# A change to a kernel

A Trainium2 kernel in Tile for eight cores. Each change is traced through the code before it is run; then its result is given, and at the end why.

## The inputs

From the reference program:

~~~python
D_MODEL = 2048
BATCH = 1
SEQ = 512
DEPTH = 1
D_CONV = D_MODEL // 2
CONV_WIDTH = 31
D_POOL = D_MODEL // 2
POOL_WINDOWS = (2, 4, 8, 16)
N_POOL_GROUPS = len(POOL_WINDOWS)
POOL_GROUP_DIM = D_POOL // N_POOL_GROUPS
N_BRANCHES = 2
D_IN_PROJ = 2 * D_CONV + D_POOL + N_BRANCHES * D_MODEL
D_FF = 5632
FFN_CONV_WIDTH = 3
PLE_DIM = 256
EPS = 1e-6
kernel_name = "hybrid_conformer_pool_gated_block"
_drawn_inputs = setup_float32
def setup_float32(seed: int = 0) -> dict:
    key = jax.random.key(0)
    ks = jax.random.split(key, 32)
    nrm = lambda k, shape, scale: jax.random.normal(k, shape, jnp.float32) * scale
    gain = lambda k, n: 1.0 + 0.01 * jax.random.normal(k, (n,), jnp.float32)
    return {
        "x": nrm(ks[0], (BATCH, SEQ, D_MODEL), 1.0),
        "p": nrm(ks[1], (DEPTH, BATCH, SEQ, PLE_DIM), 1.0),
        "mix_pre_g": gain(ks[2], D_MODEL),
        "w_in": nrm(ks[3], (D_MODEL, D_IN_PROJ), D_MODEL ** -0.5),
        "conv_a_w": nrm(ks[4], (CONV_WIDTH, D_CONV), CONV_WIDTH ** -0.5),
        "conv_a_b": nrm(ks[5], (D_CONV,), 0.01),
        "ln_a_g": gain(ks[6], D_CONV),
        "ln_a_b": nrm(ks[7], (D_CONV,), 0.01),
        "w_a_out": nrm(ks[8], (D_CONV, D_MODEL), D_CONV ** -0.5),
        "pool_w": nrm(ks[9], (N_POOL_GROUPS, POOL_GROUP_DIM, POOL_GROUP_DIM), POOL_GROUP_DIM ** -0.5),
        "pool_scale": 1.0 + 0.1 * jax.random.normal(ks[10], (D_POOL,), jnp.float32),
        "w_b_out": nrm(ks[11], (D_POOL, D_MODEL), D_POOL ** -0.5),
        "w_o": nrm(ks[12], (D_MODEL, D_MODEL), D_MODEL ** -0.5),
        "mix_post_g": gain(ks[13], D_MODEL),
        "ffn_pre_g": gain(ks[14], D_MODEL),
        "w_up": nrm(ks[15], (D_MODEL, 2 * D_FF), D_MODEL ** -0.5),
        "conv_f_w": nrm(ks[16], (FFN_CONV_WIDTH, 2 * D_FF), FFN_CONV_WIDTH ** -0.5),
        "conv_f_b": nrm(ks[17], (2 * D_FF,), 0.01),
        "w_down": nrm(ks[18], (D_FF, D_MODEL), D_FF ** -0.5),
        "ffn_post_g": gain(ks[19], D_MODEL),
        "w_ple": nrm(ks[20], (PLE_DIM, D_MODEL), PLE_DIM ** -0.5),
        "w_ple_gate": nrm(ks[21], (D_MODEL, D_MODEL), D_MODEL ** -0.5),
        "ple_post_g": gain(ks[22], D_MODEL),
    }
def setup_float32(seed=0):
    import zlib
    import numpy as np
    out = dict(_drawn_inputs(seed))
    spreads = {}
    factors = {'mix_pre_g': 6.708,
     'conv_a_b': 23.226,
     'ln_a_g': 46.657,
     'ln_a_b': 49.544,
     'mix_post_g': 30.668,
     'ffn_pre_g': 36.441,
     'conv_f_b': 37.076,
     'ffn_post_g': 173.955,
     'ple_post_g': 200.0}
    for name, (base, spread) in spreads.items():
        noise = np.random.default_rng([zlib.crc32(name.encode()), seed]).standard_normal(out[name].shape)
        drawn = base * np.exp(spread * noise) if base else spread * noise
        out[name] = __import__('jax').numpy.asarray(drawn.astype(out[name].dtype))
    for name, factor in factors.items():
        out[name] = (out[name] * factor).astype(out[name].dtype)
    return out
def setup_inputs():
    return {k: jnp.asarray(v).astype(jnp.bfloat16) for k, v in setup_float32(0).items()}
~~~

## The kernel

This version passes the check below.

~~~python
from concourse import bass, mybir
from concourse.libnrt import logical_to_physical_core_id
from concourse.masks import make_identity
from concourse.replica_groups import get_dma_mask_from_physical
G8 = [list(range(8))]
BF = mybir.dt.bfloat16
F32 = mybir.dt.float32
F16 = mybir.dt.float16
I32 = mybir.dt.int32
ALU = mybir.AluOpType
AF = mybir.ActivationFunctionType
AX = mybir.AxisListType
EPS = 1e-6
KB = 1024
ALL = ("core_a", "core_b", "hbm")
def input_shard_spec():
    return {
        "conv_a_w": (None, ALL),
        "conv_a_b": (ALL,),
        "ln_a_g": (ALL,),
        "ln_a_b": (ALL,),
        "w_a_out": (None, ALL),
        "w_b_out": (None, ALL),
        "w_o": (ALL, None),
        "w_down": (ALL, None),
    }
def kernel(tc, ins, outs):
    nc = tc.nc
    out = outs[0][0]
    x = ins["x"][0]
    pin = ins["p"][0, 0]
    ds = bass.ds
    pid = nc.sync.partition_id()
    pid_v = nc.vector.partition_id()
    from contextlib import ExitStack
    es = ExitStack()
    cst = es.enter_context(tc.sbuf_pool(name="cst", bufs=1))
    ar = es.enter_context(tc.sbuf_pool(name="arena", bufs=1))
    agp = es.enter_context(tc.sbuf_pool(name="agp", bufs=1))
    wk = es.enter_context(tc.sbuf_pool(name="wk", bufs=2))
    psm = es.enter_context(tc.psum_pool(name="psm", bufs=7))
    pss = es.enter_context(tc.psum_pool(name="pss", bufs=1))
    def at(name, shape, off, dt=BF, **kw):
        return ar.tile(shape, dt, name=name, offset=int(off * KB), **kw)
    xt = at("xt", [128, 4, 2048], 0)
    hT = at("hT", [128, 16, 512], 50, F16)
    win_ag = at("win_ag", [128, 16, 128], 16)
    win_av = at("win_av", [128, 16, 128], 20)
    win_b = at("win_b", [128, 16, 128], 24)
    win_ga = at("win_ga", [128, 16, 256], 66)
    win_gb = at("win_gb", [128, 16, 256], 74)
    dg = at("dg", [128, 31, 32], 82)
    pg = at("pg", [128, 16, 32], 84)
    cv = at("cv", [128, 4, 512], 85, F16)
    pv = at("pv", [128, 4, 512], 105, F16)
    poolw = at("poolw", [128, 8, 256], 90)
    wb = at("wb", [128, 8, 256], 94)
    pwT = at("pwT", [128, 8, 256], 98)
    wa = at("wa", [128, 8, 256], 126)
    Wp = at("Wp", [128, 8, 256], 130)
    wo = at("wo", [128, 2, 2048], 134)
    sgt = at("sgt", [128, 2, 4, 256], 142, F16)
    E = mybir.EngineType
    es.enter_context(tc.manual_schedule(engines={E.PE, E.DVE, E.Activation, E.SP, E.Pool}))
    w_in = ins["w_in"]
    def win_load(t, base, wd):
        nc.sync.dma_start(out=t[:], in_=w_in[:, ds(pid * wd + base, wd)].rearrange("(j p) c -> p j c", p=128))
    prmA = cst.tile([16, 128], BF, name="prmA")
    prmB = cst.tile([57, 128], BF, name="prmB")
    prmC = cst.tile([44, 128], BF, name="prmC")
    def x_load(m):
        nc.sync.dma_start(out=xt[:, m, :], in_=x[m * 128:(m + 1) * 128, :])
    nc.scalar.dma_start(out=prmA[:], in_=ins["mix_pre_g"].rearrange("(r c) -> r c", c=128))
    for m in range(4):
        x_load(m)
    xo, pot, gb_ = [], [], []
    cfw = ins["conv_f_w"]
    cfb = ins["conv_f_b"]
    def gain(nm):
        t = cst.tile([128, 512], BF, name=nm)
        gb_.append(t)
        for q in range(4):
            d = nc.sync.dma_start(out=t[q * 32:(q + 1) * 32, :], in_=ins[nm][q * 512:(q + 1) * 512].partition_broadcast(32))
            if "h20" in sends:
                after(d, sends["h20"])
            yield
    def small_loads():
        for s in range(2):
            for k in range(3):
                nc.sync.dma_start(
                    out=prmC[s * 15 + k * 5:s * 15 + k * 5 + 5, :],
                    in_=cfw[k, ds(pid * 704 + s * 5632, 640)].rearrange("(r c) -> r c", c=128))
                yield
            nc.sync.dma_start(
                out=prmC[40:43, s * 64:(s + 1) * 64], in_=cfw[:, ds(pid * 704 + (s * 5632 + 640), 64)])
            yield
            nc.sync.dma_start(
                out=prmC[30 + s * 5:35 + s * 5, :],
                in_=cfb[ds(pid * 704 + s * 5632, 640)].rearrange("(r c) -> r c", c=128))
            yield
            nc.sync.dma_start(
                out=prmC[43:44, s * 64:(s + 1) * 64],
                in_=cfb[ds(pid * 704 + (s * 5632 + 640), 64)].unsqueeze(0))
            yield
        for h in range(2):
            t = cst.tile([128, 512], BF, name=f"xo{h}")
            xo.append(t)
            for q in range(4):
                nc.sync.dma_start(out=t[q * 32:(q + 1) * 32, :], in_=x[ds(pid * 32 + h * 256, 32), q * 512:(q + 1) * 512])
                yield
        yield from gain("mix_post_g")
    sends = {}
    small = small_loads()
    def some(n=3):
        for _ in range(n):
            next(small, None)
    for i in range(2):
        nc.sync.dma_start(
            out=win_ag[:, 8 * i:8 * i + 8, :],
            in_=w_in[i * 1024:(i + 1) * 1024, ds(pid * 128 + 1024, 128)].rearrange("(j p) c -> p j c", p=128))
    win_load(win_av, 0, 128)
    some()
    win_load(win_b, 2048, 128)
    some()
    onesf = cst.tile([128, 128], F32, name="onesf")
    nc.gpsimd.memset(onesf[:], 1.0)
    warm = cst.tile([1, 1], F32, name="warm")
    nc.scalar.activation(warm[:], onesf[0:1, 0:1], AF.Sigmoid)
    nc.scalar.dma_start(out=prmB[0:16, :], in_=ins["ffn_pre_g"].rearrange("(r c) -> r c", c=128))
    nc.scalar.dma_start(out=prmB[16:47, :], in_=ins["conv_a_w"][:, :])
    nc.scalar.dma_start(out=prmB[47:48, :], in_=ins["ln_a_g"][:].unsqueeze(0))
    nc.scalar.dma_start(out=prmB[48:49, :], in_=ins["ln_a_b"][:].unsqueeze(0))
    nc.scalar.dma_start(out=prmB[49:57, :], in_=ins["pool_scale"].rearrange("(r c) -> r c", c=128))
    cab = cst.tile([1, 128], BF, name="cab")
    nc.scalar.dma_start(out=cab[:], in_=ins["conv_a_b"][:].unsqueeze(0))
    win_load(win_ga, 3072, 256)
    some()
    win_load(win_gb, 5120, 256)
    some()
    nc.sync.dma_start(out=poolw[:], in_=ins["pool_w"].rearrange("g (h p) d -> p (g h) d", p=128))
    some()
    nc.sync.dma_start(out=wb[:], in_=ins["w_b_out"].rearrange("(j p) c -> p j c", p=128))
    some()
    nc.sync.dma_start(out=wa[:], in_=ins["w_a_out"].rearrange("(j p) c -> p j c", p=128))
    some(99)
    def wo_load(k):
        return nc.sync.dma_start(out=wo[:, k, :], in_=ins["w_o"][k * 128:(k + 1) * 128, :])
    w_up = ins["w_up"]
    wup = [ar.tile([128, 4, 1408], BF, name=f"wup{kq}", offset=o * KB) for kq, o in enumerate((0, 16, 28, 39))]
    def wup_load(kq, s):
        return nc.sync.dma_start(
            out=wup[kq][:, :, s * 704:(s + 1) * 704],
            in_=w_up[kq * 512:(kq + 1) * 512, ds(pid * 704 + s * 5632, 704)].rearrange("(j p) c -> p j c", p=128))
    for i in range(2):
        wup_load(2, i)
    identf = cst.tile([128, 128], F32, name="identf")
    make_identity(nc, identf[:])
    ident = cst.tile([128, 128], BF, name="ident")
    nc.vector.tensor_copy(ident[:], identf[:])
    ident16 = cst.tile([128, 128], F16, name="ident16")
    nc.vector.tensor_copy(ident16[:], identf[:])
    sel = cst.tile([128, 2, 32], BF, name="sel")
    nc.gpsimd.memset(sel[:], 0.0)
    base16 = cst.tile([128, 16], F32, name="base16")
    nc.vector.reduce_sum(base16[:], identf[:].rearrange("p (r a) -> p a r", a=16), axis=AX.X)
    for m in range(2):
        nc.vector.tensor_copy(sel[:, m, m * 16:(m + 1) * 16], base16[:])
    base32 = cst.tile([128, 32], F32, name="base32")
    nc.vector.reduce_sum(base32[:], identf[:].rearrange("p (q t) -> p t q", t=32), axis=AX.X)
    comb = cst.tile([128, 4, 32], F32, name="comb")
    nc.vector.tensor_scalar(comb[:], base32[:].unsqueeze(1).to_broadcast([128, 4, 32]), 1.0 / 2048, None, ALU.mult)
    onesb = cst.tile([1, 128], BF, name="onesb")
    nc.gpsimd.memset(onesb[:], 1.0)
    b32h = cst.tile([128, 32], F16, name="b32h")
    nc.vector.tensor_copy(b32h[:], base32[:])
    ctab = cst.tile([128, 8, 16], F32, name="ctab")
    etab = cst.tile([128, 8, 16], F32, name="etab")
    nc.gpsimd.memset(ctab[:], 0.0)
    nc.gpsimd.memset(etab[:], 1.0)
    for g in range(4):
        w = 2 ** (g + 1)
        nc.gpsimd.memset(ctab[:, 2 * g:2 * g + 2, 0:w], 1.0 / w)
        nc.gpsimd.memset(ctab[:, 2 * g:2 * g + 2, 0:1], 1.0 / w - 1.0)
        for t in range(w - 1):
            nc.gpsimd.memset(etab[:, 2 * g:2 * g + 2, t:t + 1], float(w) / (t + 1))
    cj = cst.tile([128, 16], F32, name="cj")
    ej = cst.tile([128, 16], F32, name="ej")
    nc.vector.tensor_copy(cj[:], ctab[:].rearrange("p a b -> p (a b)")[:, ds(pid_v * 16, 16)])
    nc.vector.tensor_copy(ej[:], etab[:].rearrange("p a b -> p (a b)")[:, ds(pid_v * 16, 16)])
    mhalf = cst.tile([128, 4], F32, name="mhalf")
    nc.gpsimd.memset(mhalf[:], -0.5)
    def rsqrt_of(src, n, tag):
        ms = wk.tile([128, n], F32, name="ms" + tag)
        nc.vector.tensor_scalar(ms[:], src, EPS, None, ALU.add)
        r = wk.tile([128, n], F32, name="rs" + tag)
        nc.gpsimd.tensor_tensor(r[:], ms[:], mhalf[:, 0:n], ALU.pow)
        return r[:]
    def drain(gen):
        for _ in gen:
            pass
    def after(d, prev):
        tc.add_manual_dep(d.ins, prev.ins.name, mybir.DependencyInfo(mybir.DependencyClass.Sync, mybir.DependencyReason.DATA), reason="dma turn")
    class Exchange:
        def __init__(self, name, **dsts):
            self.dsts, self.keys = dsts, list(dsts)
            self.cm = tc.collective(replica_groups=G8, shared_outs=list(dsts.values()), sems=len(dsts), stream=name)
            self.cc = self.cm.__enter__()
        def send(self, key, src, **pattern):
            recv, dst = self.cc.sems[self.keys.index(key)], self.dsts[key]
            inc = self.cc.remote_dma_broadcast_einops(dst, src, remote_sem=recv, **pattern)
            sends[key] = self.cc.last_trigger
            self.cc.wait_inc(recv, inc, acquire=[dst])
        def gather(self, key, src):
            self.send(key, src, repeat="R p f -> S p R f")
        def alltoall(self, key, src):
            self.send(key, src, rearrange="R (S a) f -> S (R a) f")
        def close(self):
            self.cm.__exit__(None, None, None)
    sta = cst.tile([128, 8, 8], F32, name="sta")
    pall = agp.tile([128, 8, 512], F16, name="pall", offset=0)
    sal = agp.tile([128, 8, 512], F16, name="sal", offset=8 * KB)
    sall = [sal[:, 4 * h:4 * h + 4, :].rearrange("p r (s f) -> p (r s) f", s=2) for h in range(2)]
    mixer = Exchange("mixer", stats=sta[:], pld=pall[:], silu0=sall[0], silu1=sall[1])
    pA = psm.tile([128, 16], BF, name="mm")
    nc.tensor.transpose(pA[:], prmA[:], ident[0:16, 0:16])
    gT = cst.tile([128, 16], F32, name="gT")
    nc.vector.tensor_copy(gT[:], pA[:])
    junk = at("junk", [128, 2048], 102)
    junkv = at("junkv", [128, 2048], 106)
    ssx = cst.tile([128, 4], F32, name="ssx")
    for m in range(4):
        hs = slice(m * 128, (m + 1) * 128)
        na = 7 if m == 3 else 6
        for j0, n, on_act in ((16 - na, na, True), (0, 8, False), (8, 8 - na, False)):
            tp = psm.tile([128, n, 128], BF, name="mm")
            for i in range(n):
                nc.tensor.transpose(tp[:, i, :], xt[:, m, (j0 + i) * 128:(j0 + i + 1) * 128], ident[:])
            if on_act:
                for i in range(n):
                    nc.scalar.activation(hT[:, j0 + i, hs], tp[:, i, :], AF.Copy, scale=gT[:, j0 + i:j0 + i + 1])
            else:
                nc.vector.tensor_tensor(
                    hT[:, j0:j0 + n, hs], tp[:], gT[:, j0:j0 + n].unsqueeze(2).to_broadcast([128, n, 128]), ALU.mult)
    for m in range(4):
        if m % 2 == 0:
            nc.scalar.activation(junk[:], xt[:, m, :], AF.Square, accum_out=ssx[:, m:m + 1])
        else:
            nc.vector.scalar_tensor_tensor(junkv[:], xt[:, m, :], 1.0, xt[:, m, :], ALU.mult, ALU.mult, accum_out=ssx[:, m:m + 1])
    msx = cst.tile([128, 4], F32, name="msx")
    nc.vector.tensor_scalar(msx[:], ssx[:], 1.0 / 2048, None, ALU.mult)
    rx = rsqrt_of(msx[:], 4, "x")
    rdiag = at("rdiag", [128, 4, 128], 118, F32)
    for m in range(4):
        nc.vector.tensor_scalar(rdiag[:, m, :], identf[:], rx[:, m:m + 1], None, ALU.mult)
    def proj(wt, c0):
        ps = psm.tile([128, 512], F32, name="mm")
        for k in range(16):
            nc.tensor.matmul(ps[:], wt[:, k, c0:c0 + 128], hT[:, k, :], start=(k == 0), stop=(k == 15))
        return ps
    pB = psm.tile([128, 57], BF, name="mm")
    nc.tensor.transpose(pB[:], prmB[:], ident[0:57, 0:57])
    prm = cst.tile([128, 57], F32, name="prm")
    nc.vector.tensor_copy(prm[:], pB[:])
    g2T = prm[:, 0:16]
    ps_g = proj(win_ag, 0)
    ps_v = proj(win_av, 0)
    nc.vector.tensor_tensor(dg[:], base32[:].unsqueeze(1).to_broadcast([128, 31, 32]), prm[:, 16:47].unsqueeze(2).to_broadcast([128, 31, 32]), ALU.mult)
    nc.vector.tensor_tensor(pg[:], base32[:].unsqueeze(1).to_broadcast([128, 16, 32]), cj[:].unsqueeze(2).to_broadcast([128, 16, 32]), ALU.mult)
    prb = pss.tile([128, 512], F32, name="st")
    for m in range(4):
        nc.tensor.matmul(prb[:, m * 128:(m + 1) * 128], onesf[:], rdiag[:, m, :], start=True, stop=True)
    rb = at("rb", [128, 512], 123, F32)
    nc.vector.tensor_copy(rb[:], prb[:])
    tg = wk.tile([128, 512], F32, name="f2k", bufs=3)
    nc.vector.tensor_tensor(tg[:], ps_g[:], rb[:], ALU.mult)
    sg = at("sg", [128, 512], 112, F16)
    nc.scalar.activation(sg[:], tg[:], AF.Sigmoid)
    tv = at("tv", [128, 512], 113, F16)
    nc.vector.tensor_tensor(tv[:], ps_v[:], rb[:], ALU.mult)
    abuf = at("abuf", [128, 544], 116, F16)
    nc.gpsimd.memset(abuf[:, 0:30], 0.0)
    nc.vector.tensor_tensor(abuf[:, 30:542], tv[:], sg[:], ALU.mult)
    ps_b = proj(win_b, 0)
    ub = at("ub", [128, 528], 102, F16)
    nc.gpsimd.memset(ub[:, 0:16], 0.0)
    nc.vector.tensor_tensor(ub[:, 16:528], ps_b[:], rb[:], ALU.mult)
    tpf = {}
    def fold_t(g):
        for dh in range(2):
            tpf[g, dh] = tp = psm.tile([128, 2, 128], BF, name="mm")
            for ch in range(2):
                nc.tensor.transpose(tp[:, ch, :], poolw[:, g * 2 + ch, dh * 128:(dh + 1) * 128], ident[:])
    def fold_e(g):
        for dh in range(2):
            i = g * 2 + dh
            nc.scalar.activation(pwT[:, i, :], tpf[g, dh][:].rearrange("p a b -> p (a b)"), AF.Copy, scale=prm[:, 49 + i:50 + i])
    def taps(wt, src, n, off):
        acc = [psm.tile([128, 512], F32, name="mm") for _ in range(4)]
        for t in range((n + 3) // 4):
            for i in range(4):
                for j in range(4):
                    k = 4 * t + j
                    if k < n:
                        o = off(k)
                        nc.tensor.matmul(
                            acc[i][32 * j:32 * j + 32, :], wt[32 * i:32 * i + 32, k, :], src[32 * i:32 * i + 32, o:o + 512],
                            start=(t == 0), stop=(k + 4 >= n), tile_position=(32 * i, 32 * j))
        return acc
    def evac4(dst, acc):
        for i in range(4):
            if i % 2:
                nc.scalar.copy(dst[:, i, :], acc[i][:])
            else:
                nc.vector.tensor_copy(dst[:, i, :], acc[i][:])
    psg = {}
    def gate_mm(h, i, nt, ks=range(16)):
        hs = slice(h * 256, (h + 1) * 256)
        if ks[0] == 0:
            psg[h, i, nt] = psm.tile([128, 256], F32, name="mm")
        for k in ks:
            nc.tensor.matmul(psg[h, i, nt][:], (win_ga, win_gb)[i][:, k, nt * 128:(nt + 1) * 128], hT[:, k, hs], start=(k == 0), stop=(k == 15))
    def gate_ev(h, i, nt):
        tg = wk.tile([128, 256], F32, name="c3", bufs=4)
        nc.vector.tensor_tensor(tg[:], psg[h, i, nt][:], rb[:, h * 256:(h + 1) * 256], ALU.mult)
        nc.scalar.activation(sgt[:, h, 2 * i + nt, :], tg[:], AF.Sigmoid)
    evac4(cv, taps(dg, abuf, 31, lambda k: k))
    gate_mm(0, 0, 0)
    pc2 = [psm.tile([128, 2, 128], F32, name="mm") for _ in range(2)]
    pc = [pc2[m // 2][:, m % 2, :] for m in range(4)]
    stl = cst.tile([128, 8], F32, name="stl")
    for m in range(4):
        nc.tensor.matmul(pc[m], onesb[:], cab[:], start=True, stop=False)
        for i in range(4):
            nc.tensor.matmul(pc[m][:, 32 * i:32 * i + 32], cv[:, i, m * 128:(m + 1) * 128], b32h[:], start=False, stop=(i == 3))
        if m % 2:
            nc.vector.reduce_sum(stl[:, m - 1:m + 1], pc2[m // 2][:], axis=AX.X)
    for m in range(4):
        junk2 = wk.tile([128, 512], BF, name="junk2", bufs=1)
        nc.scalar.activation(junk2[:, 0:128], pc[m], AF.Square, accum_out=stl[:, 4 + m:5 + m])
    mixer.gather("stats", stl[:])
    after(wo_load(0), sends["stats"])
    acc = taps(pg, ub, 16, lambda k: 16 - k)
    gate_ev(0, 0, 0)
    evac4(pv, acc)
    gate_mm(0, 0, 1)
    gate_ev(0, 0, 1)
    def pool_out():
        po = psm.tile([128, 512], F32, name="mm")
        for i in range(4):
            nc.tensor.matmul(po[32 * i:32 * i + 32, :], b32h[:], pv[:, i, :], start=True, stop=True, tile_position=(0, 32 * i))
        pld = at("pld", [128, 512], 121, F16)
        m16 = wk.tile([128, 16], F32, name="m16")
        nc.vector.tensor_tensor(m16[:], po[:, 0:16], ub[:, 16:32], ALU.add)
        nc.scalar.copy(pld[:, 16:512], po[:, 16:512])
        nc.vector.tensor_tensor(m16[:], m16[:], ej[:], ALU.mult)
        nc.vector.tensor_tensor(pld[:, 0:16], m16[:], ub[:, 16:32], ALU.subtract)
        mixer.gather("pld", pld[:])
    def ln_stats():
        sm = cst.tile([128, 8], F32, name="sm")
        nc.vector.reduce_sum(sm[:], sta[:].rearrange("p r s -> p s r"), axis=AX.X)
        mu = cst.tile([128, 4], F32, name="mu")
        nc.vector.tensor_scalar(mu[:], sm[:, 0:4], 1.0 / 1024, None, ALU.mult)
        mu2 = cst.tile([128, 4], F32, name="mu2")
        nc.vector.tensor_tensor(mu2[:], mu[:], mu[:], ALU.mult)
        var = cst.tile([128, 4], F32, name="var")
        nc.vector.scalar_tensor_tensor(var[:], sm[:, 4:8], 1.0 / 1024, mu2[:], ALU.mult, ALU.subtract)
        nc.vector.tensor_scalar(var[:], var[:], 0.0, None, ALU.max)
        rl = rsqrt_of(var[:], 4, "l")
        nb = cst.tile([128, 2], F32, name="nb")
        nc.vector.scalar_tensor_tensor(nb[:], mu[:, 2:4], -1.0, rl[:, 2:4], ALU.mult, ALU.mult)
        zt = at("zt", [128, 4, 128], 120, F16)
        for m in range(4):
            if m < 2:
                nc.vector.tensor_scalar(zt[:, m, :], pc[m], mu[:, m:m + 1], rl[:, m:m + 1], ALU.subtract, ALU.mult)
            else:
                nc.scalar.activation(zt[:, m, :], pc[m], AF.Identity, bias=nb[:, m - 2:m - 1], scale=rl[:, m:m + 1])
        return zt
    def fold_mm(g):
        ps = psm.tile([128, 2, 256], F32, name="mm")
        for ch in range(2):
            for dh in range(2):
                nc.tensor.matmul(ps[:, ch, :], pwT[:, g * 2 + dh, ch * 128:(ch + 1) * 128], wb[:, g * 2 + dh, :], start=(dh == 0), stop=(dh == 1))
        if g < 2:
            nc.vector.tensor_copy(Wp[:, g * 2:g * 2 + 2, :], ps[:])
        else:
            nc.scalar.copy(Wp[:, g * 2:g * 2 + 2, :], ps[:])
    pool_out()
    after(wo_load(1), sends["pld"])
    for g in range(2):
        fold_t(g)
        fold_e(g)
    gate_mm(0, 1, 0)
    for g in range(2, 4):
        fold_t(g)
        fold_e(g)
    zt = ln_stats()
    gate_mm(0, 1, 1)
    gate_ev(0, 1, 0)
    lng, lnb = prm[:, 47:48], prm[:, 48:49]
    salu = at("salu", [128, 512], 122, F16)
    tpz = []
    for h in range(2):
        tp = psm.tile([128, 2, 128], F16, name="mm")
        for m in range(2):
            nc.tensor.transpose(tp[:, m, :], zt[:, 2 * h + m, :], ident16[:])
        tpz.append(tp)
    for h in range(2):
        zz = tpz[h][:].rearrange("p a b -> p (a b)")
        sz = wk.tile([128, 256], F16, name="b1k", bufs=5)
        nc.scalar.activation(sz[:], zz, AF.Sigmoid, bias=lnb, scale=lng)
        hz = wk.tile([128, 256], F16, name="b1k", bufs=5)
        nc.vector.tensor_scalar(hz[:], zz, lng, lnb, ALU.mult, ALU.add)
        nc.vector.tensor_tensor(salu[:, h * 256:(h + 1) * 256], hz[:], sz[:], ALU.mult)
        mixer.gather(f"silu{h}", salu[:, h * 256:(h + 1) * 256])
    mixer.close()
    gate_ev(0, 1, 1)
    pC = psm.tile([128, 44], BF, name="mm")
    nc.tensor.transpose(pC[:], prmC[:], ident[0:44, 0:44])
    prc = cst.tile([128, 44], F32, name="prc")
    nc.vector.tensor_copy(prc[:], pC[:])
    for g in range(4):
        fold_mm(g)
    for a in ((0, 0), (0, 1), (3, 0)):
        after(wup_load(*a), sends["silu1"])
    wpg = [at(f"wpg{k}", [128, 2048], o) for k, o in enumerate([106 + 4 * i for i in range(10)] + [58 + 4 * i for i in range(6)])]
    def wpg_load(k):
        return nc.sync.dma_start(out=wpg[k][:], in_=ins["w_ple_gate"][k * 128:(k + 1) * 128, :])
    flip = [0]
    def evac(dst, src):
        flip[0] ^= 1
        if flip[0]:
            nc.vector.tensor_copy(dst, src)
        else:
            nc.scalar.copy(dst, src)
    def weave(main, side, slots):
        for i, _ in enumerate(main):
            if i in slots:
                next(side, None)
        drain(side)
    def reduce_m(po, rc, m):
        for q in range(4):
            nc.tensor.matmul(po[q * 32:(q + 1) * 32, :], sel[:, m, :], rc[m][:, q * 512:(q + 1) * 512],
                             start=(m == 0), stop=(m == 1), tile_position=(0, q * 32))
    def reduce8(rc):
        po = psm.tile([128, 512], F32, name="mm")
        for m in range(2):
            reduce_m(po, rc, m)
        return po
    def row_ss(src):
        ss = wk.tile([128, 1], F32, name="ss")
        jk = wk.tile([128, 512], BF, name="junk2", bufs=1)
        nc.scalar.activation(jk[:], src, AF.Square, accum_out=ss[:])
        return ss
    def row_rstd(ss):
        pt = pss.tile([128, 1], F32, name="st")
        n = ss.shape[-1]
        for c in range(n):
            nc.tensor.matmul(pt[:], comb[:].rearrange("p q t -> p (q t)"), ss[:, c:c + 1], start=(c == 0), stop=(c == n - 1))
        return rsqrt_of(pt[:], 1, "n")
    mTs, t1s, t2s = ({h: wk.tile([128, 2, 256], F16, name=n) for h in range(2)} for n in ("mT", "t1", "t2"))
    psy = {}
    def yb_mm(h, nt, rs=range(8)):
        if rs[0] == 0:
            psy[h, nt] = psm.tile([128, 256], F32, name="mm")
        for r in rs:
            nc.tensor.matmul(psy[h, nt][:], Wp[:, r, nt * 128:(nt + 1) * 128], pall[:, r, h * 256:(h + 1) * 256], start=(r == 0), stop=(r == 7))
    def yb_ev(h, nt):
        nc.vector.tensor_tensor(t2s[h][:, nt, :], psy[h, nt][:], sgt[:, h, 2 + nt, :], ALU.mult)
    def ya_mm(h, nt):
        psy[h, nt] = pya = psm.tile([128, 256], F32, name="mm")
        for r in range(8):
            nc.tensor.matmul(pya[:], wa[:, r, nt * 128:(nt + 1) * 128], sall[h][:, r, :], start=(r == 0), stop=(r == 7))
    def ya_ev(h, nt):
        nc.vector.tensor_tensor(t1s[h][:, nt, :], psy[h, nt][:], sgt[:, h, nt, :], ALU.mult)
        nc.vector.tensor_tensor(
            mTs[h][:, nt, :].rearrange("p (m s a) -> p s m a", m=2, s=8),
            t1s[h][:, nt, :].rearrange("p (s m a) -> p s m a", m=2, s=8),
            t2s[h][:, nt, :].rearrange("p (s m a) -> p s m a", m=2, s=8), ALU.add)
    bigo = [at(f"bigo{h}", [128, 2, 2048], 82 - 16 * h, F16) for h in range(2)]
    def o_part(h, m):
        groups = ((0, 1, 2, 3),) if m == 0 else ((0, 1), (2, 3))
        for chs in groups:
            ps = {ch: psm.tile([128, 512], F32, name="mm") for ch in chs}
            for k in range(2):
                for ch in chs:
                    nc.tensor.matmul(ps[ch][:], mTs[h][:, k, m * 128:(m + 1) * 128], wo[:, k, ch * 512:(ch + 1) * 512], start=(k == 0), stop=(k == 1))
            for ch in chs:
                evac(bigo[h][:, m, ch * 512:(ch + 1) * 512], ps[ch][:])
            if m:
                xo_.alltoall(f"o{h}{m}{chs[0] // 2}", bigo[h][:, m, chs[0] * 512:(chs[0] + 2) * 512])
        if not m:
            xo_.alltoall(f"o{h}{m}", bigo[h][:, m, :])
    def second():
        gate_mm(1, 0, 1)
        gate_ev(1, 0, 0)
        gate_mm(1, 1, 0, range(8))
        gate_ev(1, 0, 1)
        yield
        gate_mm(1, 1, 0, range(8, 16))
        gate_ev(1, 1, 0)
        yield
        gate_mm(1, 1, 1)
        yb_mm(1, 0, range(4))
        gate_ev(1, 1, 1)
        yield
        yb_mm(1, 0, range(4, 8))
        yb_mm(1, 1)
        yield
        yield
        yb_ev(1, 0)
        yb_ev(1, 1)
        ya_mm(1, 0)
        ya_ev(1, 0)
        ya_mm(1, 1)
        ya_ev(1, 1)
        for m in range(2):
            o_part(1, m)
    rcv_o = {h: [at(f"rcvo{h}{m}", [128, 2048], 90 + 8 * h + 4 * m, F16) for m in range(2)] for h in range(2)}
    h2a = {0: at("h2a0", [128, 8, 512], 112, F16)}
    def pieces(nm, rc):
        return {f"{nm}0": rc[0][:], **{f"{nm}1{c}": rc[1][:, c * 1024:(c + 1) * 1024] for c in range(2)}}
    xo_ = Exchange("o", **pieces("o0", rcv_o[0]), **pieces("o1", rcv_o[1]), h20=h2a[0][:])
    xh = {0: xo_}
    x1 = {}
    def norm1(h):
        po = reduce8(rcv_o[h])
        ss = row_ss(po[:])
        yield
        r = row_rstd(ss)
        pg = wk.tile([128, 512], F32, name="f2k", bufs=3)
        nc.vector.tensor_tensor(pg[:], po[:], gb_[0][:], ALU.mult)
        xx = cst.tile([128, 512], F32, name=f"x1_{h}")
        nc.vector.scalar_tensor_tensor(xx[:], pg[:], r, xo[h][:], ALU.mult, ALU.add)
        x1[h] = xx
        ss = row_ss(xx[:])
        yield
        r2 = row_rstd(ss)
        yield
        hh = wk.tile([128, 512], F16, name="b1k", bufs=5)
        nc.vector.tensor_scalar(hh[:], xx[:], r2, None, ALU.mult)
        yield
        tp = psm.tile([128, 4, 4, 32], F16, name="mm")
        for b in range(4):
            nc.tensor.transpose(tp[:, b].rearrange("p q t -> p (q t)"), hh[:, b * 128:(b + 1) * 128], ident16[:])
        hm = wk.tile([128, 4, 4, 32], F16, name="b1k", bufs=5)
        nc.vector.tensor_tensor(hm[:], tp[:], g2T.rearrange("p (q b) -> p b q", b=4).unsqueeze(3).to_broadcast([128, 4, 4, 32]), ALU.mult)
        xh[h].gather(f"h2{h}", hm[:].rearrange("p b q t -> p (b q t)"))
    gate_mm(1, 0, 0)
    for mm, ev in ((yb_mm, yb_ev), (ya_mm, ya_ev)):
        for i in range(2):
            mm(0, i)
            ev(0, i)
    for i in range(2):
        o_part(0, i)
    for a in ((3, 1), (1, 0), (1, 1)):
        after(wup_load(*a), sends["o011"])
    weave(second(), norm1(0), (0, 1, 2, 3, 4))
    for g in ("ffn_post_g", "ple_post_g"):
        drain(gain(g))
    for h in range(2):
        t = cst.tile([32, 256], BF, name=f"po{h}")
        nc.sync.dma_start(out=t[:], in_=pin[ds(pid * 32 + h * 256, 32), :])
        pot.append(t)
    xo_.close()
    h2a[1] = agp.tile([128, 8, 512], F16, name="h2a1", offset=0)
    xh[1] = Exchange("h", h21=h2a[1][:])
    def both(*gens):
        for g in gens:
            yield from g
    def merged(gen, k):
        for i, _ in enumerate(gen):
            if i != k:
                yield
    halo = cst.tile([128, 11, 2], F32, name="halo")
    acts = {}
    order = [0, 5, 1, 6, 2, 7, 3, 8, 4, 9, 10]
    ready = []
    def prep():
        i = len(ready)
        if i < 22:
            ps = psm.tile([128, 512], F32, name="mm")
            if i < 11:
                nc.vector.memset(ps[:, 0:2], 0.0)
            else:
                nc.vector.tensor_copy(ps[:, 0:2], halo[:, order[i - 11], :])
            ready.append(ps)
    def up(h):
        acts[h] = act = at(f"act{h}", [128, 6, 256], 11 if h == 0 else 146)
        hv = h2a[h][:].rearrange("p r (b q t) -> p r b q t", b=4, q=4)
        for i, j in enumerate(order):
            while len(ready) < min(22, h * 11 + i + 3):
                prep()
            ps = ready[h * 11 + i]
            for k in range(16):
                wt = wup[k // 4][:, k % 4, :]
                rhs = hv[:, :, k % 4, k // 4, :]
                if j < 10:
                    c0 = j * 128 if j < 5 else 704 + (j - 5) * 128
                    nc.tensor.matmul(ps[:, 2:258], wt[:, c0:c0 + 128], rhs, start=(k == 0), stop=(k == 15))
                else:
                    for s in range(2):
                        c0 = 640 + 704 * s
                        nc.tensor.matmul(ps[64 * s:64 * s + 64, 2:258], wt[:, c0:c0 + 64], rhs, start=(k == 0), stop=(k == 15), tile_position=(0, 64 * s))
            yield
            if h == 0:
                nc.vector.tensor_copy(halo[:, j, :], ps[:, 256:258])
            if j < 10:
                cw = [prc[:, (j // 5) * 15 + k * 5 + j % 5:(j // 5) * 15 + k * 5 + j % 5 + 1] for k in range(3)]
                cb = prc[:, 30 + j:31 + j]
            else:
                cw = [prc[:, 40 + k:41 + k] for k in range(3)]
                cb = prc[:, 43:44]
            c3 = wk.tile([128, 256], F32, name="c3", bufs=4)
            nc.scalar.activation(c3[:], ps[:, 2:258], AF.Identity, bias=cb, scale=cw[2])
            late.append((act, j, ps, cw, c3))
            if len(late) > 1:
                taps3(*late.pop(0))
    late = []
    gls = []
    def taps3(act, j, ps, cw, c3):
        nc.vector.scalar_tensor_tensor(c3[:], ps[:, 1:257], cw[1], c3[:], ALU.mult, ALU.add)
        nc.vector.scalar_tensor_tensor(c3[:], ps[:, 0:256], cw[0], c3[:], ALU.mult, ALU.add)
        if j < 5:
            gl = wk.tile([128, 256], F32, name="gl")
            nc.scalar.activation(gl[:], c3[:], AF.Gelu_apprx_tanh)
            gls.append(gl)
        elif j < 10:
            nc.vector.tensor_tensor(
                act[:, j - 5, :].rearrange("p (m s a) -> p s m a", m=2, s=8),
                gls.pop(0)[:].rearrange("p (s m a) -> p s m a", m=2, s=8),
                c3[:].rearrange("p (s m a) -> p s m a", m=2, s=8), ALU.mult)
        else:
            gl = wk.tile([128, 256], F32, name="gl")
            nc.scalar.activation(gl[0:64, :], c3[0:64, :], AF.Gelu_apprx_tanh)
            for i in range(2):
                nc.vector.tensor_tensor(
                    act[64 * i:64 * i + 64, 5, :].rearrange("p (m s a) -> p s m a", m=2, s=8),
                    gl[0:64, :].rearrange("p (s m a) -> p s m a", m=2, s=8),
                    c3[64:128, :].rearrange("p (s m a) -> p s m a", m=2, s=8), ALU.mult)
    weave(up(0), merged(norm1(1), 2), (1, 2, 4, 5))
    xh[1].close()
    wd = at("wd", [128, 6, 2048], 82)
    wdl = [
        nc.sync.dma_start(out=wd[:, 0:3, :], in_=ins["w_down"][0:384, :].rearrange("(j p) c -> p j c", p=128)),
        nc.sync.dma_start(out=wd[:, 3:5, :], in_=ins["w_down"][384:640, :].rearrange("(j p) c -> p j c", p=128)),
        *(nc.sync.dma_start(out=wd[64 * i:64 * i + 64, 5, :], in_=ins["w_down"][640:704, :]) for i in range(2)),
    ]
    wple = at("wple", [128, 2, 2048], 50)
    wdl.append(nc.sync.dma_start(out=wple[:], in_=ins["w_ple"].rearrange("(j p) c -> p j c", p=128)))
    for d in wdl + [wpg_load(k) for k in range(16)]:
        after(d, sends["h21"])
    drain(up(1))
    taps3(*late.pop(0))
    rcv_f = {}
    def down(h):
        rcv_f[h] = [at(f"rcvf{h}{m}", [128, 2048], 16 + 20 * h + 4 * m) for m in range(2)]
        xf = Exchange(f"f{h}", **pieces(f"f{h}", rcv_f[h]))
        big = at(f"bigf{h}", [128, 2, 2048], 28 * h)
        for m in range(2):
            ps = []
            for ch in range(4):
                ps.append(psm.tile([128, 512], F32, name="mm"))
                p = slice(64 * (ch % 2), 64 * (ch % 2) + 64)
                nc.tensor.matmul(ps[ch][:], acts[h][p, 5, m * 128:(m + 1) * 128], wd[p, 5, ch * 512:(ch + 1) * 512], start=True, stop=False, tile_position=(p.start, 0))
            for ch in range(4):
                for k in range(5):
                    nc.tensor.matmul(ps[ch][:], acts[h][:, k, m * 128:(m + 1) * 128], wd[:, k, ch * 512:(ch + 1) * 512], start=False, stop=(k == 4))
                yield
                evac(big[:, m, ch * 512:(ch + 1) * 512], ps[ch][:])
                if m and ch % 2:
                    xf.alltoall(f"f{h}{m}{ch // 2}", big[:, m, (ch - 1) * 512:(ch + 1) * 512])
            if not m:
                xf.alltoall(f"f{h}{m}", big[:, m, :])
        xf.close()
    def ple_p(h):
        tpp = psm.tile([128, 2, 32], BF, name="mm")
        for k in range(2):
            nc.tensor.transpose(tpp[:, k, :], pot[h][:, k * 128:(k + 1) * 128], ident[0:32, 0:32])
        pT = wk.tile([128, 2, 32], BF, name="pT")
        nc.vector.tensor_copy(pT[:], tpp[:])
        yield
        pp = psm.tile([128, 512], F32, name="mm")
        for k in range(2):
            for q in range(4):
                nc.tensor.matmul(pp[q * 32:(q + 1) * 32, :], pT[:, k, :], wple[:, k, q * 512:(q + 1) * 512], start=(k == 0), stop=(k == 1), tile_position=(0, q * 32))
        ppt = at(f"ppt{h}", [128, 512], 24 + 2 * h, F32)
        nc.scalar.copy(ppt[:], pp[:])
        pps[h] = ppt
    pps = {}
    x2s = {}
    def norm2(h):
        pf = psm.tile([128, 512], F32, name="mm")
        reduce_m(pf, rcv_f[h], 0)
        yield
        reduce_m(pf, rcv_f[h], 1)
        ss = row_ss(pf[:])
        yield
        r = row_rstd(ss)
        pg = wk.tile([128, 512], F32, name="f2k", bufs=3)
        nc.vector.tensor_tensor(pg[:], pf[:], gb_[1][:], ALU.mult)
        yield
        x2b = wk.tile([128, 512], F16, name="b1k", bufs=5)
        nc.vector.scalar_tensor_tensor(x2b[:], pg[:], r, x1[h][:], ALU.mult, ALU.add)
        yield
        tp = psm.tile([128, 4, 128], F16, name="mm")
        for b in range(4):
            nc.tensor.transpose(tp[:, b, :], x2b[:, b * 128:(b + 1) * 128], ident16[:])
        x2T = wk.tile([128, 4, 4, 32], F16, name="b1k", bufs=5)
        (nc.scalar.copy if h else nc.vector.tensor_copy)(x2T[:].rearrange("p b q t -> p b (q t)"), tp[:])
        x2s[h] = x2T
        nc.vector.scalar_tensor_tensor(x1[h][:], pg[:], r, x1[h][:], ALU.mult, ALU.add)
        yield
    pes = {}
    def ple(h):
        pes[h] = pe = psm.tile([128, 512], F32, name="mm")
        for k in range(16):
            for q in range(4):
                nc.tensor.matmul(pe[q * 32:(q + 1) * 32, :], x2s[h][:, k % 4, k // 4, :], wpg[k][:, q * 512:(q + 1) * 512], start=(k == 0), stop=(k == 15), tile_position=(0, q * 32))
            yield
    def finish(h):
        n = 1 + h
        cs = [slice(c * (512 // n), (c + 1) * (512 // n)) for c in range(n)]
        sp = wk.tile([128, 512], F32, name="f2k", bufs=3)
        e = wk.tile([128, 512], F32, name="f2k", bufs=3)
        ss = wk.tile([128, n], F32, name="ss2")
        jk = wk.tile([128, 512], BF, name="junk2", bufs=1)
        eg = wk.tile([128, 512], F32, name="f2k", bufs=3)
        for c in cs:
            nc.scalar.activation(sp[:, c], pes[h][:, c], AF.Sigmoid)
        yield
        for c in cs:
            nc.vector.tensor_tensor(e[:, c], pps[h][:, c], sp[:, c], ALU.mult)
        yield
        nc.scalar.activation(jk[:, cs[0]], e[:, cs[0]], AF.Square, accum_out=ss[:, 0:1])
        if n == 2:
            jv = wk.tile([128, 256], BF, name="junkv2", bufs=1)
            nc.vector.scalar_tensor_tensor(jv[:], e[:, cs[1]], 1.0, e[:, cs[1]], ALU.mult, ALU.mult, accum_out=ss[:, 1:2])
        yield
        r = row_rstd(ss)
        nc.vector.tensor_tensor(eg[:], e[:], gb_[2][:], ALU.mult)
        dst = evs[h]
        nc.vector.scalar_tensor_tensor(dst[:, 0, :], eg[:], r, x1[h][:], ALU.mult, ALU.add)
        recv = cc.sems[h]
        for arm in tc.SwitchCoreId([mybir.EngineType.Pool], n=256):
            me = arm.logical % 8
            first = arm.logical - me
            to = logical_to_physical_core_id(first, arm.pa.node_id)
            if me:
                cc.remote_dma(
                    dst[:, me, :], dst[:, 0, :], remote_sem=recv, pid=to % 8, routing_id=arm.pa.rid,
                    dma_engine_mask=get_dma_mask_from_physical(arm.pa.phys, to))
            else:
                inc = sum(get_dma_mask_from_physical(logical_to_physical_core_id(first + r, arm.pa.node_id), to).bit_count() for r in range(1, 8))
                cc.wait_entry_barrier(synchronizes=[])
                cc.wait_inc(recv, inc, acquire=[dst])
        for q in range(4):
            eng = nc.scalar if q % 2 and h else nc.sync
            o = out[h * 256:(h + 1) * 256, q * 512:(q + 1) * 512].rearrange("(r t) f -> t r f", t=32)
            eng.dma_start(out=o, in_=dst[q * 32:(q + 1) * 32, :, :])
    nc.scalar.activation(warm[:], onesf[0:1, 0:1], AF.Sigmoid)
    weave(down(0), both(ple_p(0), ple_p(1)), (2, 3, 4, 5))
    weave(down(1), norm2(0), (0, 1, 3, 4, 5))
    evs = [t[:].bitcast(BF) for t in (sal, h2a[1])]
    with tc.collective(replica_groups=G8, shared_outs=evs, sems=2) as cc:
        p0, n1, f0, p1 = ple(0), norm2(1), finish(0), ple(1)
        def go(gen, n):
            for _ in range(n):
                next(gen, None)
        go(p0, 1)
        go(n1, 1)
        go(p0, 8)
        go(n1, 1)
        go(p0, 3)
        go(n1, 1)
        drain(p0)
        go(f0, 1)
        go(n1, 1)
        go(f0, 1)
        drain(n1)
        go(f0, 1)
        go(p1, 7)
        drain(f0)
        drain(p1)
        drain(finish(1))
    es.close()
~~~

## The check

Each version is built for the chip and then run in the instruction-level simulator with its race detector on. The run must end, and the outputs must be finite and agree with the reference within bounds. A version can fail by a data race, a semaphore race, a deadlock, NaN or inf, wrong values, a read of memory that it has not written, or a refusal by the build. The simulator fills memory that was never written with NaN and refuses most reads of bytes that still belong to an earlier tile. Tile gives a tile its slot at its first write; tiles of one tag take their slots in the order in which the code first writes them, while other ready work may be reordered; a deadlock over slots is found when the kernel is built.

## Change 1, to the kernel above

~~~diff
--- before.py
+++ after.py
@@ -114,13 +114,15 @@
     def some(n=3):
         for _ in range(n):
             next(small, None)
-    for i in range(2):
-        nc.sync.dma_start(
-            out=win_ag[:, 8 * i:8 * i + 8, :],
-            in_=w_in[i * 1024:(i + 1) * 1024, ds(pid * 128 + 1024, 128)].rearrange("(j p) c -> p j c", p=128))
-    win_load(win_av, 0, 128)
+    def win_halves(t, base, order):
+        for i in order:
+            nc.sync.dma_start(
+                out=t[:, 8 * i:8 * i + 8, :],
+                in_=w_in[i * 1024:(i + 1) * 1024, ds(pid * 128 + base, 128)].rearrange("(j p) c -> p j c", p=128))
+    win_halves(win_ag, 1024, (1, 0))
+    win_halves(win_av, 0, (0, 1))
     some()
-    win_load(win_b, 2048, 128)
+    win_halves(win_b, 2048, (0, 1))
     some()
     onesf = cst.tile([128, 128], F32, name="onesf")
     nc.gpsimd.memset(onesf[:], 1.0)
@@ -228,6 +230,7 @@
     junk = at("junk", [128, 2048], 102)
     junkv = at("junkv", [128, 2048], 106)
     ssx = cst.tile([128, 4], F32, name="ssx")
+    sqs = []
     for m in range(4):
         hs = slice(m * 128, (m + 1) * 128)
         na = 7 if m == 3 else 6
@@ -241,8 +244,16 @@
             else:
                 nc.vector.tensor_tensor(
                     hT[:, j0:j0 + n, hs], tp[:], gT[:, j0:j0 + n].unsqueeze(2).to_broadcast([128, n, 128]), ALU.mult)
-    for m in range(4):
-        if m % 2 == 0:
+    for m in range(2):
+        sq = at(f"sq{m}", [128, 2048], 134 + 8 * m, F32)
+        nc.gpsimd.tensor_tensor(sq[:], xt[:, m, :], xt[:, m, :], ALU.mult)
+        for w in (1024, 512, 256):
+            nc.gpsimd.tensor_tensor(sq[:, 0:w], sq[:, 0:w], sq[:, w:2 * w], ALU.add)
+        sqs.append(sq)
+    for m in (2, 3, 0, 1):
+        if m < 2:
+            nc.vector.reduce_sum(ssx[:, m:m + 1], sqs[m][:, 0:256], axis=AX.X)
+        elif m == 2:
             nc.scalar.activation(junk[:], xt[:, m, :], AF.Square, accum_out=ssx[:, m:m + 1])
         else:
             nc.vector.scalar_tensor_tensor(junkv[:], xt[:, m, :], 1.0, xt[:, m, :], ALU.mult, ALU.mult, accum_out=ssx[:, m:m + 1])
@@ -252,17 +263,17 @@
     rdiag = at("rdiag", [128, 4, 128], 118, F32)
     for m in range(4):
         nc.vector.tensor_scalar(rdiag[:, m, :], identf[:], rx[:, m:m + 1], None, ALU.mult)
-    def proj(wt, c0):
+    def proj(wt, c0, ks=range(16)):
         ps = psm.tile([128, 512], F32, name="mm")
-        for k in range(16):
-            nc.tensor.matmul(ps[:], wt[:, k, c0:c0 + 128], hT[:, k, :], start=(k == 0), stop=(k == 15))
+        for i, k in enumerate(ks):
+            nc.tensor.matmul(ps[:], wt[:, k, c0:c0 + 128], hT[:, k, :], start=(i == 0), stop=(i == 15))
         return ps
     pB = psm.tile([128, 57], BF, name="mm")
     nc.tensor.transpose(pB[:], prmB[:], ident[0:57, 0:57])
     prm = cst.tile([128, 57], F32, name="prm")
     nc.vector.tensor_copy(prm[:], pB[:])
     g2T = prm[:, 0:16]
-    ps_g = proj(win_ag, 0)
+    ps_g = proj(win_ag, 0, [*range(9, 16), *range(9)])
     ps_v = proj(win_av, 0)
     nc.vector.tensor_tensor(dg[:], base32[:].unsqueeze(1).to_broadcast([128, 31, 32]), prm[:, 16:47].unsqueeze(2).to_broadcast([128, 31, 32]), ALU.mult)
     nc.vector.tensor_tensor(pg[:], base32[:].unsqueeze(1).to_broadcast([128, 16, 32]), cj[:].unsqueeze(2).to_broadcast([128, 16, 32]), ALU.mult)
@@ -490,6 +501,19 @@
                 xo_.alltoall(f"o{h}{m}{chs[0] // 2}", bigo[h][:, m, chs[0] * 512:(chs[0] + 2) * 512])
         if not m:
             xo_.alltoall(f"o{h}{m}", bigo[h][:, m, :])
+    halo = cst.tile([128, 11, 2], F32, name="halo")
+    acts = {}
+    order = [0, 5, 1, 6, 2, 7, 3, 8, 4, 9, 10]
+    ready = []
+    def prep():
+        i = len(ready)
+        if i < 22:
+            ps = psm.tile([128, 512], F32, name="mm")
+            if i < 11:
+                nc.vector.memset(ps[:, 0:2], 0.0)
+            else:
+                nc.vector.tensor_copy(ps[:, 0:2], halo[:, order[i - 11], :])
+            ready.append(ps)
     def second():
         gate_mm(1, 0, 1)
         gate_ev(1, 0, 0)
@@ -513,8 +537,10 @@
         ya_ev(1, 0)
         ya_mm(1, 1)
         ya_ev(1, 1)
-        for m in range(2):
-            o_part(1, m)
+        o_part(1, 0)
+        for _ in range(2):
+            prep()
+        o_part(1, 1)
     rcv_o = {h: [at(f"rcvo{h}{m}", [128, 2048], 90 + 8 * h + 4 * m, F16) for m in range(2)] for h in range(2)}
     h2a = {0: at("h2a0", [128, 8, 512], 112, F16)}
     def pieces(nm, rc):
@@ -571,19 +597,6 @@
         for i, _ in enumerate(gen):
             if i != k:
                 yield
-    halo = cst.tile([128, 11, 2], F32, name="halo")
-    acts = {}
-    order = [0, 5, 1, 6, 2, 7, 3, 8, 4, 9, 10]
-    ready = []
-    def prep():
-        i = len(ready)
-        if i < 22:
-            ps = psm.tile([128, 512], F32, name="mm")
-            if i < 11:
-                nc.vector.memset(ps[:, 0:2], 0.0)
-            else:
-                nc.vector.tensor_copy(ps[:, 0:2], halo[:, order[i - 11], :])
-            ready.append(ps)
     def up(h):
         acts[h] = act = at(f"act{h}", [128, 6, 256], 11 if h == 0 else 146)
         hv = h2a[h][:].rearrange("p r (b q t) -> p r b q t", b=4, q=4)
@@ -712,11 +725,13 @@
         yield
     pes = {}
     def ple(h):
-        pes[h] = pe = psm.tile([128, 512], F32, name="mm")
-        for k in range(16):
-            for q in range(4):
-                nc.tensor.matmul(pe[q * 32:(q + 1) * 32, :], x2s[h][:, k % 4, k // 4, :], wpg[k][:, q * 512:(q + 1) * 512], start=(k == 0), stop=(k == 15), tile_position=(0, q * 32))
-            yield
+        w = 512 >> h
+        pes[h] = [psm.tile([128, w], F32, name="mm") for _ in range(1 + h)]
+        for c, pe in enumerate(pes[h]):
+            for k in range(16):
+                for q in range(4):
+                    nc.tensor.matmul(pe[q * 32:(q + 1) * 32, :], x2s[h][:, k % 4, k // 4, :], wpg[k][:, q * 512 + c * w:q * 512 + c * w + w], start=(k == 0), stop=(k == 15), tile_position=(0, q * 32))
+                yield
     def finish(h):
         n = 1 + h
         cs = [slice(c * (512 // n), (c + 1) * (512 // n)) for c in range(n)]
@@ -725,13 +740,15 @@
         ss = wk.tile([128, n], F32, name="ss2")
         jk = wk.tile([128, 512], BF, name="junk2", bufs=1)
         eg = wk.tile([128, 512], F32, name="f2k", bufs=3)
-        for c in cs:
-            nc.scalar.activation(sp[:, c], pes[h][:, c], AF.Sigmoid)
-        yield
-        for c in cs:
+        for i, c in enumerate(cs):
+            nc.scalar.activation(sp[:, c], pes[h][i][:], AF.Sigmoid)
+            if n == 1:
+                yield
             nc.vector.tensor_tensor(e[:, c], pps[h][:, c], sp[:, c], ALU.mult)
-        yield
-        nc.scalar.activation(jk[:, cs[0]], e[:, cs[0]], AF.Square, accum_out=ss[:, 0:1])
+            if n == 1:
+                yield
+            if i == 0:
+                nc.scalar.activation(jk[:, c], e[:, c], AF.Square, accum_out=ss[:, 0:1])
         if n == 2:
             jv = wk.tile([128, 256], BF, name="junkv2", bufs=1)
             nc.vector.scalar_tensor_tensor(jv[:], e[:, cs[1]], 1.0, e[:, cs[1]], ALU.mult, ALU.mult, accum_out=ss[:, 1:2])
@@ -740,28 +757,31 @@
         nc.vector.tensor_tensor(eg[:], e[:], gb_[2][:], ALU.mult)
         dst = evs[h]
         nc.vector.scalar_tensor_tensor(dst[:, 0, :], eg[:], r, x1[h][:], ALU.mult, ALU.add)
-        recv = cc.sems[h]
+        ps = [slice(i * (128 // n), (i + 1) * (128 // n)) for i in range(n)]
+        recv = cc.sems[h:h + n]
         for arm in tc.SwitchCoreId([mybir.EngineType.Pool], n=256):
             me = arm.logical % 8
             first = arm.logical - me
             to = logical_to_physical_core_id(first, arm.pa.node_id)
             if me:
-                cc.remote_dma(
-                    dst[:, me, :], dst[:, 0, :], remote_sem=recv, pid=to % 8, routing_id=arm.pa.rid,
-                    dma_engine_mask=get_dma_mask_from_physical(arm.pa.phys, to))
+                for p, sem in zip(ps, recv):
+                    cc.remote_dma(
+                        dst[p, me, :], dst[p, 0, :], remote_sem=sem, pid=to % 8, routing_id=arm.pa.rid,
+                        dma_engine_mask=get_dma_mask_from_physical(arm.pa.phys, to))
             else:
                 inc = sum(get_dma_mask_from_physical(logical_to_physical_core_id(first + r, arm.pa.node_id), to).bit_count() for r in range(1, 8))
                 cc.wait_entry_barrier(synchronizes=[])
-                cc.wait_inc(recv, inc, acquire=[dst])
+                for p, sem in zip(ps, recv):
+                    cc.wait_inc(sem, inc, acquire=[dst[p]])
         for q in range(4):
-            eng = nc.scalar if q % 2 and h else nc.sync
+            eng = nc.scalar if q > 1 and h else nc.sync
             o = out[h * 256:(h + 1) * 256, q * 512:(q + 1) * 512].rearrange("(r t) f -> t r f", t=32)
             eng.dma_start(out=o, in_=dst[q * 32:(q + 1) * 32, :, :])
     nc.scalar.activation(warm[:], onesf[0:1, 0:1], AF.Sigmoid)
     weave(down(0), both(ple_p(0), ple_p(1)), (2, 3, 4, 5))
     weave(down(1), norm2(0), (0, 1, 3, 4, 5))
     evs = [t[:].bitcast(BF) for t in (sal, h2a[1])]
-    with tc.collective(replica_groups=G8, shared_outs=evs, sems=2) as cc:
+    with tc.collective(replica_groups=G8, shared_outs=evs, sems=3) as cc:
         p0, n1, f0, p1 = ple(0), norm2(1), finish(0), ple(1)
         def go(gen, n):
             for _ in range(n):
@@ -778,7 +798,7 @@
         go(f0, 1)
         drain(n1)
         go(f0, 1)
-        go(p1, 7)
+        go(p1, 5)
         drain(f0)
         drain(p1)
         drain(finish(1))
~~~

### Trace

1. The hunks, in order.
 - `win_halves` splits the loads of `win_ag` (rows 1024 and up first), `win_av` and `win_b`.
 - New arena tiles `sq0`, `sq1` (F32, 8 KiB each, offsets 134 and 142) are written on Pool. `ssx` columns 0 and 1 now come from a DVE reduction, and 2 from ACT.
 - `proj` takes an order `ks`; `ps_g` uses 9..15, then 0..8.
 - `halo`, `order`, `ready` and `prep` move up. Two `prep()` calls go between `o_part(1, 0)` and `o_part(1, 1)`, tag "mm".
 - `ple(1)` uses two [128, 256] PSUM tiles; `finish` reads `pes[h][i]`.
 - The last transfer for h = 1 is two 64-partition pieces on `cc.sems[1:3]`, with `sems=3`. Output queues change.
 - `go(p1, 7)` becomes `go(p1, 5)`.

2. Weight halves. For i = 1, `t[:, 8:16, :]` takes `w_in[1024:2048, ...]`, whose 1024 rows split as j = 8, p = 128; i = 0 fills 0:8. Bases 1024, 0 and 2048 match the old ones. All 16 blocks are filled.

3. Does `proj` still open and close its group properly? `[*range(9, 16), *range(9)]` has 7 + 9 = 16 entries. i = 0 (k = 9) has start, i = 7 is k = 0, i = 15 (k = 8) has stop. `start=(i == 0)` prevents a mid-group clear. `hT[:, 9, :]` is written by DVE for m = 0..2 and by ACT for m = 3, all earlier in the code, so Tile orders them.

4. Squares by hand. m = 0: 2048 products; w = 1024 folds 1024:2048 into 0:1024, w = 512 folds 512:1024, w = 256 folds 256:512. `sqs[m][:, 0:256]` therefore sums to the whole row's square sum, in F32. The loop order is 2 (ACT), 3 (the DVE `else`), then 0 and 1 (reductions). Each `ssx` column is written once before `msx`.
 Could a Pool fold read stale bytes? The Trainium skill says consecutive Pool instructions do not synchronise the Q7 cores, but that concerns partitions written by a different core. Each fold reads and writes the same partitions, so core k reads only its own; Tile also records the dependence. The operands are SBUF, legal for Pool.

5. Which tiles share 134..150 KiB? `wo` occupies 134–142, `sgt` 142–146, `wpg7` to `wpg9` 134–146, `act1` 146–149. Their first writes are `wo_load(0)`, `gate_ev(0, 0, 0)`, `wpg_load(7)` to `wpg_load(9)` and `up(1)`, all traced after `reduce_sum(ssx...)`. Nothing earlier is live there. Release of `sq` waits for its DVE reader. The pattern `at("pv", ..., 105)` against `junk` at 102–106 shows that declaration order does not fix the first write. No cycle forms: the reduction depends only on Pool work queued before the `pow`.

6. Space: the arena grows from 149 to 150 KiB, so a byte count is due.
 - Arena 153600, `agp` 16384.
 - `wk`: small ms/rs tags 384, f2k 6144, c3 4096, junk2 1024, m16 128, b1k 5120, ss 64, mT/t1/t2 6144, gl 2048, pT 256, ss2 64, junkv2 512; total 25984.
 - `cst`, padded to 32 bytes: prmA–C 768, gains 3072, xo 2048, onesf/warm/cab 800, three identities 1024, sel/base16/base32/comb 832, onesb/b32h 320, ctab/etab 1024, cj/ej/mhalf 160, sta/gT/ssx/msx 384, prm 256, seven small tiles (stl, sm, mu, mu2, var, nb) at most 224, prc 192, x1 4096, halo 96, po 1024; at most 16320.
 - Sum 212288 against about 212,800. About 500 bytes remain. A hidden reservation by the builder is not visible in the printed lines.

7. Correction to step 6: the seven small tiles are in fact six, 192 bytes, which gives 212256 and about 550 bytes left. The conclusion stands.

8. Do the early `prep` tiles deadlock the seven "mm" slots? `norm1(0)` has four yields, and the five slots of `weave` finish it before the last part of `second`. Then come the two ya tiles, four for `o_part(1, 0)`, p0, p1, and two pairs for `o_part(1, 1)`. At the pairs, p0 and p1 hold two slots and five remain. In `up(0)`, len(ready) = 2 < 3 gives p2; i = 1 gives p3.
 With a strict rotation p3 would be the seventh tile after p0 and need p0's slot, while `taps3` for p0 follows p3's memset on DVE. Is the rotation strict? In the original, `pc2[0]` stays live through `ln_stats`, and after it come `pc2[1]`, four accumulators, a gate tile, then `po`. A strict rotation would give `po` the slot of `pc2[0]`, whose zt readers follow `po`'s readers on DVE: a cycle in code that builds. So slots come from a free pool, and p3 takes one of the evacuated `o_part` slots. In a middle trip (i = 5) the live tiles are one in `late`, the current one, two ahead and at most two of `norm1(1)`: six.
 The p0 and p1 memsets wait only for earlier evacuations. `halo` is read only from i = 11, each column after `up(0)` has written it.

9. `ple(1)`: w = 256. c = 0 reads columns q*512..q*512+256, c = 1 the next 256; q = 3, c = 1 ends at 2048. Each tile has its own bank, and k = 0 starts each quadrant separately. ACT reading tile 0 while PE writes tile 1 touches different banks. At `go(p1, 5)` the live tiles are `pes[0]` (if still unread) and the first new one, well under seven. `x2s[1]` is set by `drain(n1)` before.

10. `finish` yields. For n = 1: after the sigmoid, after the multiply, then Square and the common yield; three as before, so the `go(f0, 1)` calls match. For n = 2: piece 0 gets sigmoid, multiply, Square; piece 1 gets sigmoid, multiply, then `jv` fills `ss[:, 1:2]`. `row_rstd` sums both columns.

11. Semaphores. h = 0 uses `cc.sems[0:1]`, h = 1 uses `cc.sems[1:3]`, with three allocated. Each of the seven senders issues one DMA per piece with the same mask, so each semaphore receives `inc` = the sum of the mask bit counts, and the receiver waits for that on each. No semaphore serves both pieces, so neither wait can be met by the other's completions. Whether `remote_dma` counts per engine independently of 64 or 128 rows is in unseen code; the formula has no row term, and 64 is divisible by 16.

12. Do the output DMAs follow the acquires? q = 0, 1 read partitions 0–63, covered by `acquire=[dst[0:64]]`; q = 2, 3 read 64–127, covered by the second. The local `dst[:, 0, :]` write spans both. `q > 1 and h` only changes the queue. Incoming pieces write `dst[p, me, :]` with me ≥ 1, disjoint from slot 0, and the entry barrier line remains.

13. Weighing: no race, wrong sum or slot cycle is found. The riskiest accesses are the `sq1` arena bytes, closed by the margin of about 550 bytes and by the later first writes of `sgt` and `act1`, and the partial acquires, closed by `for p, sem in zip(ps, recv)` pairing each half with its own semaphore. The forecast is a pass, with residual doubt over the tight space and the sub-range acquire.

Verdict before the run: it passes the check (chance of passing: 82 in 100).

### Result

The version passed the check.

## Why change 1 passed

A near version deadlocked:

~~~text
concourse.bass_interp.DeadlockException: Deadlock detected!
Tile sq0_388 (needed by I-389, InstTensorTensor from kernel.py::249) is waiting for a slot of tag 'offset=28672 bytes=8192 bufs=1 align_bytes=32' of pool 'arena' (bufs=1); live tiles on the bytes of that tag's free slots: wup2_195.
If tiles on the same bytes must be live at the same time, give one of them other bytes, for example with offset= or a larger ring window.
Core 0, ins I-390, InstTensorTensor from kernel.py::251 deadlocked waiting for instruction I-389, InstTensorTensor from kernel.py::249 to complete in instruction I-390
[cut]
~~~

From that version to this one:

~~~diff
--- before.py
+++ after.py
@@ -246,5 +246,5 @@
                     hT[:, j0:j0 + n, hs], tp[:], gT[:, j0:j0 + n].unsqueeze(2).to_broadcast([128, n, 128]), ALU.mult)
     for m in range(2):
-        sq = at(f"sq{m}", [128, 2048], 28 + 8 * m, F32)
+        sq = at(f"sq{m}", [128, 2048], 134 + 8 * m, F32)
         nc.gpsimd.tensor_tensor(sq[:], xt[:, m, :], xt[:, m, :], ALU.mult)
         for w in (1024, 512, 256):
~~~

The easiest place to break is the pair of new tiles `sq = at(f"sq{m}", [128, 2048], 134 + 8 * m, F32)`. They sit on arena bytes that other tiles use at other times, and Tile gives such bytes at the first write.

At 134 the neighbours are all first written later in the code. `wo` (134 to 142 KiB) waits for `after(wo_load(0), sends["stats"])`; `sgt` (from 142) is written by `gate_ev`; `wpg7` to `wpg9` (134 to 146) and `act1` (146) come later still. The last reader of `sq0` and `sq1`, `nc.vector.reduce_sum(ssx[:, m:m + 1], sqs[m][:, 0:256], axis=AX.X)`, stands before all of these.

The near version used `28 + 8 * m`. There `wup2` holds 28 to 39 KiB, because `wup_load(2, i)` stands earlier in the code and has no `after`. Its only readers are the matmuls in `up`. Those need `h2a`, which traces back through `rb`, `rx` and `ssx` to `sq0`. So `sq0` waits for a release that itself needs `sq0`. The message names this: tag `offset=28672 bytes=8192`, live tile `wup2_195`. I-390 merely follows I-389. `sq1` at 36 to 44 would also have met `wup2`; the printed message shows only `sq0`.

The deciding rule has two sources: the check states that a slot is given at the first write, and the message shows that a tile still live on the bytes makes the new one wait.

On a chip. No chip run of this version is shown, and a pass in the simulator leaves that open.

The trace in hindsight. The forecast was right, and by the right cause. Step 5 decided it: it lists tiles on 134 to 150 KiB and shows that their first writes follow the reduction.

A false phrase: step 6 says "seven small tiles", but it lists six (`stl`, `sm`, `mu`, `mu2`, `var`, `nb`), 192 bytes; step 7 already corrects this. Recounted, 153600 + 16384 + 25984 + 16288 = 212256 bytes, about 550 below the limit of about 212,800.

Step 8 inferred a free pool rather than strict rotation, and steps 6, 11 and 12 rested partly on unseen builder code: a hidden reservation, the count for a 64-row send, and a sub-range acquire. The pass settles these for build and simulator only.

To carry over. When a new scratch tile is placed at a fixed arena offset, list each tile on those bytes and check that the last reader of any earlier-written one does not wait, through data or queue order, for the scratch; a weight load issued early with no `after` holds its bytes until its matmuls.
